# A change to a kernel

A Trainium2 kernel in raw Bass. Each change is traced through the code before it is run; then its result is given, and at the end why.

## The inputs

From the reference program:

~~~python
D_MODEL = 1024
BATCH = 1
SEQ = 1024
DEPTH = 1
N_META = 16
HGRN_HEAD_V = 128
HGRN_WIDTH = D_MODEL // 2
HGRN_HEADS = HGRN_WIDTH // HGRN_HEAD_V
HGRN_EXPAND = 128
HGRN_KDIM = HGRN_HEADS * HGRN_EXPAND
CHUNK = 64
POOL_WINDOWS = (2, 4, 8, 16)
POOL_GROUPS = len(POOL_WINDOWS)
POOL_WIDTH = D_MODEL // 2
POOL_GROUP_DIM = POOL_WIDTH // POOL_GROUPS
D_FF = 2816
CONV_WIDTH = 3
EPS = 1e-6
LOG_FLOOR = 1e-30
SPLITS = (HGRN_KDIM, HGRN_KDIM, HGRN_WIDTH, HGRN_WIDTH, POOL_WIDTH, D_MODEL, D_MODEL)
IN_COLS = sum(SPLITS)
ATT_HEADS = 8
ATT_KV_HEADS = 2
ATT_HEAD_DIM = 64
ATT_GROUP = ATT_HEADS // ATT_KV_HEADS
WINDOW = 128
BLOCK = 128
ML_HEADS = 4
ML_HEAD_DIM = 128
ML_CHUNK = 64
CONV_WIDTH_2 = 4
MEM_LEN = 256
X_HEADS = 4
X_HEAD_DIM = 128
N_GROUPS = 4
EXPERTS_PER_GROUP = 8
N_EXPERTS = N_GROUPS * EXPERTS_PER_GROUP
TOP_K = 2
D_EXPERT = 512
MOE_BLOCK = 128
ATT_Q = ATT_HEADS * ATT_HEAD_DIM
ATT_KV = ATT_KV_HEADS * ATT_HEAD_DIM
ML_W = ML_HEADS * ML_HEAD_DIM
def setup_inputs(seed=0):
    out = dict(first_inputs(seed))
    for name, value in second_inputs(seed + 1).items():
        if name != "x":
            out[name + "_2"] = value
    return out
def setup_inputs(seed=0):
    import zlib
    import numpy as np
    out = dict(_drawn_inputs(seed))
    spreads = {}
    factors = {'ffn_conv_b': 3.187,
     'conv_b_2': 7.349,
     'att_sinks_2': 3.051,
     'norm_att_out_2': 5.505,
     'norm_ml_out_2': 5.01,
     'norm_cross_2': 8.0,
     'norm_mem_2': 8.0,
     'norm_ffn_2': 4.099,
     'b_router_group_2': 5.819,
     'b_router_expert_2': 6.589,
     'norm_final_2': 2.815}
    for name, (base, spread) in spreads.items():
        noise = np.random.default_rng([zlib.crc32(name.encode()), seed]).standard_normal(out[name].shape)
        drawn = base * np.exp(spread * noise) if base else spread * noise
        out[name] = __import__('jax').numpy.asarray(drawn.astype(out[name].dtype))
    for name, factor in factors.items():
        out[name] = (out[name] * factor).astype(out[name].dtype)
    return out
~~~

## The kernel

This version passes the check below. Parts that the changes do not touch are left out, as marked.

~~~python
from contextlib import ExitStack
import concourse.bass as bass
from concourse import mybir
F32 = mybir.dt.float32
F32R = mybir.dt.float32r
I32 = mybir.dt.int32
U32 = mybir.dt.uint32
ALU = mybir.AluOpType
ACT = mybir.ActivationFunctionType
AX = mybir.AxisListType
ds = bass.ds
P = 128
D = 1024
KD = D // P
SEQ = 1024
# ... lines 16 to 20 left out
TAPS = 3
LIVE = SEQ + TAPS - 1
FIRST = WIDE - LIVE
DFF = 2816
KF = DFF // P
# ... lines 26 to 34 left out
LIVES = ((0, 342), (342, 342), (684, 342))
SEQS = ((0, 512), (512, 512))
# ... lines 37 to 48 left out
MAXB = 2 * SEQ // P + NE
PAIRS = 63
ROUTER = NG + NE
def sems(ctx, nc, stage, names):
    return [nc.alloc_semaphore(name=f"{stage}_{n}") for n in names.split()]
# ... lines 54 to 57 left out
def buffer(ctx, nc, name, shape, dt=F32, side="left"):
    return ctx.enter_context(nc.sbuf_tensor(name, shape, dt, side=side))
# ... lines 60 to 92 left out
        self.loaded0, self.loaded1, self.hi_made, self.lo_made = sems(ctx, nc, name, "w_in0 w_in1 w_hi w_lo")
        self.raw, self.hi, self.lo = raw, hi, lo
        self.used = used
# ... lines 96 to 98 left out
    def high(self, act, n, s, round_):
        loads = 16
        act.wait_ge((self.loaded0, self.loaded1)[s], loads * round_ + loads)
        act.wait_ge(self.used, free(n))
        act.copy(self.hi[:, s, :, :], self.raw[:, s, :, :]).then_inc(self.hi_made, 1)
    def low(self, pool, n, s):
        pool.wait_ge(self.hi_made, n + 1)
        pool.tensor_tensor(self.lo[:, s, :, :], self.raw[:, s, :, :], self.hi[:, s, :, :], ALU.subtract).then_inc(self.lo_made, 1)
# ... lines 107 to 125 left out
def stage_load(nc, ctx, A, K, bank, h0, u, h0_dram, v_d, raw, w_in, early):
    (meta_in, gain_in, rows_in, rows_zero, ident_zero, ident_made, eps_made, made, turned, squared, rstd_made, scaled, x_turned, xn_turned, low_kept,
     high_kept, u_hi, u_lo, stored, first_hi, wv_hi, wv_lo, vmm, v_kept, v_out0, v_out1, zeros_made, zeros_out) = sems(
# ... lines 129 to 135 left out
    uh, ul = u
# ... lines 137 to 386 left out
def stage_hgrn_in(nc, ctx, A, K, bank, u, q_d, k_d, lf_d, raw, wh, wl, w_in, early):
    hi_made, lo_made, mm, taken, lb_made, chain, small, fixed, logged, q_out0, q_out1, kf_made, kf_out0, kf_out1 = sems(
# ... lines 389 to 442 left out
            def high(n):
                act.wait_ge(w_in[n % 2], 16 * (n // 2) + 16)
                if n >= 4:
                    act.wait_ge(mm, n - 1)
                act.copy(wh[:, n % 2, :, :], raw[:, n % 2, :, :]).then_inc(hi_made, 1)
# ... lines 448 to 479 left out
            def low(n):
                dve.wait_ge(hi_made, n - 1)
                dve.tensor_tensor(wl[:, n % 2, :, :], raw[:, n % 2, :, :], wh[:, n % 2, :, :], ALU.subtract).then_inc(lo_made, 1)
# ... lines 483 to 530 left out
    (w0, w1, hi_made, lo_made, dmm, kept, sig_out0, sig_out1, pool_chain, pooled, pool_out, pool_in, proj_in) = sems(
        ctx, nc, "g", "w0 w1 hi_made lo_made dmm kept sig_out0 sig_out1 pool_chain pooled pool_out pool_in proj_in")
# ... lines 533 to 680 left out
            def low(n):
                dve.wait_ge(hi_made, n + 1)
                dve.tensor_tensor(wl[:, n % 2, :, :], raw[:, n % 2, :, :], wh[:, n % 2, :, :], ALU.subtract).then_inc(lo_made, 1)
# ... lines 684 to 790 left out
            def high(n):
                act.wait_ge(w_in[n % 2], 16 * (n // 2))
                act.copy(wh[:, n % 2, :, :], raw[:, n % 2, :, :]).then_inc(hi_made, 1)
# ... lines 794 to 842 left out
     mm, b_made, a_made, z_made, z_hi, z_lo, out_in, out_hi_made, out_lo_made) = sems(
# ... lines 844 to 938 left out
            def high(n):
                act.wait_ge(w_in[n % 2], 16 * (n // 2) + 16)
                if n >= 2:
                    act.wait_ge(mm, NP * (n - 1))
                act.copy(wh[:, n % 2, :, :], raw[:, n % 2, :, :]).then_inc(hi_made, 1)
# ... lines 944 to 993 left out
            def low(n):
                dve.wait_ge(hi_made, n + 1)
                dve.tensor_tensor(wl[:, n % 2, :, :], raw[:, n % 2, :, :], wh[:, n % 2, :, :], ALU.subtract).then_inc(lo_made, 1)
# ... lines 997 to 1055 left out
def stage_project(nc, ctx, A, K, bank, name, weights, tiles_in, x, y, acc, splits, h, h_load, raw, w_in, out_raw, wh, wl, first_done, sq):
    mm, kept, squared, added, h_in0, h_in1 = sems(ctx, nc, name, "mm kept squared added h_in0 h_in1")
    h_in = (h_in0, h_in1)
# ... lines 1059 to 1061 left out
    with ExitStack() as inner:
# ... lines 1063 to 1107 left out
        def _(act):
            act.sem_inc(squared, 2)
            def square(n, s):
                act.wait_ge(kept, ready(n))
                act.wait_ge(added, free(n))
                act.activation(sq[:, s, :], y[:, ds(n, 1), 0:cols], ACT.Square).then_inc(squared, 1)
            act.sem_inc(wt.hi_made, 2)
# ... lines 1115 to 1123 left out
        def _(pool):
            pool.sem_inc(added, 2)
            pool.sem_inc(wt.lo_made, 4)
            for n in range(KD):
# ... lines 1128 to 1131 left out
                pool.wait_ge(squared, ready(n))
                if n == 0:
                    pool.tensor_copy(acc[:, :], sq[:, 0, :]).then_inc(added, 1)
# ... lines 1135 to 1153 stand in the diff
    cw, cb = VEC["conv_w"], VEC["conv_b"]
    gain = [vec[:, VEC["mix_post"] + k:VEC["mix_post"] + k + 1] for k in range(KD)]
    after = [vec[:, VEC["ffn_pre"] + k:VEC["ffn_pre"] + k + 1] for k in range(KD)]
    uh, ul = u
    NL = len(LIVES)
# ... lines 1159 to 1166 stand in the diff
    u2, c12, c22 = (t[:, 576 + j * BANK:576 + (j + 1) * BANK] for j in range(3))
    tw = temps[0]
    quads = lambda ap: ap.rearrange("p (k n) -> p k n", k=KH)
    rstd, token = g, acc
    with nc.Block() as block:
        def ring(b, q):
            return b[:, q % 4 // 2, q % 2 * KH:q % 2 * KH + KH, :]
# ... lines 1174 to 1180 stand in the diff
            if n in PLAIN:
                e, half = order(n)[i]
            elif i in (0, 4, 5):
                e, half = ((0, 0), (0, 1), (1, 1))[(0, 4, 5).index(i)]
            else:
                return quads(tw[:, {2: 0, 1: 1, 3: 2, 6: 3}[i], :]), None
            return raw[:, n % 2, e, half * KH:half * KH + KH, :], n
        def released(engine, q):
            n = tile_of(q)
            i = q - first_operand(n)
# ... lines 1191 to 1205 stand in the diff
            else:
# ... lines 1207 to 1213 stand in the diff
                if n >= 2:
                    raw_read(sp, n - 2)
                for e in range(2):
                    sp.dma_start(raw[:, n % 2, e, :, :], sources[e][:, :, n * P:(n + 1) * P]).then_inc(w_in[n % 2], 16)
            def store(n):
                sp.wait_ge(inner_made, n + 1)
# ... lines 1220 to 1222 left out
            for k in range(KD):
                sp.wait_ge(h_made, k + 1)
                sp.dma_start(h_store[:, k, :], h(k)).then_inc(stored, 16)
            load(3)
            store(0)
            for n in range(2, KF):
                if n + 2 < KF:
                    load(n + 2)
                if n == KF - 1:
                    raw_read(sp, n - 1)
                    sp.wait_ge(pmm, PRODUCTS * len(FAST) - 1)
# ... lines 1234 to 1236 left out
            raw_read(sp, KF - 1)
            down.load(sp, 2)
            down.load(sp, 3)
        @block.gpsimd
        def _(pool):
# ... lines 1242 to 1266 stand in the diff
            def three(out, q, k, xh, xl, first, last):
                pe.matmul(out, ring(wh, q)[:, k, :], xh, start=first, stop=False)
                pe.matmul(out, ring(wh, q)[:, k, :], xl, start=False, stop=False)
                return pe.matmul(out, ring(wl, q)[:, k, :], xh, start=False, stop=last)
            def slot(n, e, half):
                return first_operand(n) + order(n).index((e, half))
            def row_tile(n, k):
                for j, (c, w) in enumerate(LIVES):
                    cols = slice(c, c + w)
# ... lines 1276 to 1281 stand in the diff
                m.then_inc(u_used, 1)
# ... lines 1283 to 1289 stand in the diff
                for j, (c, w) in enumerate(HALVES):
                    cols = slice(c, c + w)
                    for k in range(KH):
                        m = three(bank[at[j]][:, 0:w], q, k, uh[row + k][:, cols], ul[row + k][:, cols], k == 0, k == KH - 1)
                m.then_inc(pmm, 1)
            def summed(q, at, j):
                for k in range(KH):
# ... lines 1297 to 1314 stand in the diff
                pe.wait_ge(lo_made, q + 3)
                if m:
                    pe.wait_ge(c22_made, m)
                summed(q + 2, B5, 0)
                pe.wait_ge(lo_made, q + 4)
# ... lines 1320 to 1326 stand in the diff
                pe.wait_ge(lo_made, q + 6)
                if m:
                    pe.wait_ge(c12_made, m)
                summed(q + 5, B3, 3)
                pe.wait_ge(lo_made, q + 7)
                pe.wait_ge(y_read, m + 1)
                for k in range(KH):
# ... lines 1334 to 1340 stand in the diff
                pe.wait_ge(sq_made, k + 1)
# ... lines 1342 to 1366 stand in the diff
            pe.wait_ge(lo_made, first_operand(KF - 1) + 2)
            pe.wait_ge(p1_kept, last)
            pe.wait_ge(c22_made, last)
            column_tile(KF - 1, 0, LIVES, GATE[KF - 1], 0).then_inc(gmm, 1)
            pe.wait_ge(lo_made, first_operand(KF - 1) + 4)
            pe.wait_ge(g_made, last)
            column_tile(KF - 1, 1, SEQS, UP[KF - 1], TAPS - 1).then_inc(down.tail_mm, 1)
        @block.scalar
        def _(act):
            def high(q):
                source, n = operand(q)
                if n is not None:
                    act.wait_ge(w_in[n % 2], 32 * (n // 2) + 32)
                else:
                    m = tile_of(q)
                    act.wait_ge(t_made, made_of(m, {2: 0, 1: 1, 3: 2, 6: 3}[q - first_operand(m)]))
                if q >= 4:
                    released(act, q - 4)
# ... lines 1385 to 1402 stand in the diff
                x.then_inc(g_std, 1)
            def gelu(n):
# ... lines 1405 to 1414 stand in the diff
                    x = act.copy(p1[:, c:c + w], bank[B1[j]][:, 0:w])
                x.then_inc(p1_kept, 1)
                high(q + 4)
                gelu(n - 1)
                for i in range(5, PRODUCTS + 4):
                    high(q + i)
            inverse_root(act, [bank[FIRST_SUMS[j]][:, 0:n] for j, (c, n) in enumerate(LIVES)], [rstd[:, c:c + n] for c, n in LIVES],
# ... lines 1422 to 1424 left out
            for k in range(KD):
                act.wait_ge(h_made, k + 1)
                act.wait_ge(sq_used, free(k))
                act.activation(part[:, k % 2, :], h(k), ACT.Square).then_inc(sq_made, 1)
                act.mul(uh[k], h(k), after[k]).then_inc(u_hi, 1)
            high(4)
            high(5)
            act.wait_ge(sq_used, ready(KD - 1))
# ... lines 1433 to 1457 stand in the diff
            gelu(KF - 2)
            keep_gate(KF - 1)
# ... lines 1460 to 1462 left out
            act.wait_ge(conv3, KF)
            act.activation(part[:, (KF - 1) % 2, 0:SEQ], part[:, (KF - 1) % 2, 0:SEQ], ACT.Gelu_apprx_tanh).then_inc(down.tail_gelu, 1)
        @block.vector
        def _(dve):
            taps = vec[:, cw:cw + TAPS * KF].rearrange("p (j k) -> p j k", j=TAPS)
            def scale(k):
                dve.scalar_tensor_tensor(y[:, k, :], y[:, k, :], gain[k], rstd[:, :], ALU.mult, ALU.mult).then_inc(scaled, 1)
            def add(k):
                dve.wait_ge(scaled, k + 1)
                dve.tensor_tensor(h(k), h(k), y[:, k, :], ALU.add).then_inc(h_made, 1)
            def low(k):
                dve.wait_ge(u_hi, k + 1)
                dve.scalar_tensor_tensor(ul[k], h(k), after[k], uh[k], ALU.mult, ALU.subtract).then_inc(u_lo, 1)
# ... lines 1476 to 1478 left out
            def stream(k):
                dve.wait_ge(stored, 16 * KD)
                dve.wait_ge(u_lo, k + 1)
                dve.wait_ge(sq_made, k + 1)
                dve.scalar_tensor_tensor(h(k), h(k), after[k], token[:, :], ALU.mult, ALU.mult).then_inc(v_made, 1)
            def stream_low(k):
                dve.wait_ge(v_hi, k + 1)
                dve.tensor_tensor(ul[k], h(k), uh[k], ALU.subtract).then_inc(v_lo, 1)
            def sums(kk):
                to = temps[kk % 2]
# ... lines 1489 to 1498 stand in the diff
                dve.tensor_tensor(to[:, 1, :], to[:, 0, :], a0, ALU.subtract).then_inc(s_made, 2)
                dve.wait_ge(s_made, KH * kk + 3)
                dve.tensor_tensor(to[:, 3, :], a1, to[:, 1, :], ALU.subtract).then_inc(s_made, 1)
            def sums_low(kk):
                for j in range(KH):
                    dve.wait_ge(s_hi, KH * kk + j + 1)
                    dve.tensor_tensor(sm[:, kk, 1, j, :], temps[kk % 2][:, j, :], sm[:, kk, 0, j, :], ALU.subtract).then_inc(s_lo, 1)
            def conv(n):
# ... lines 1507 to 1517 stand in the diff
                dve.wait_ge(conv2, n + 1)
# ... lines 1519 to 1534 stand in the diff
                    m = dve.tensor_tensor(half, half, by, ALU.mult)
                m.then_inc(inner_made, 1)
# ... lines 1537 to 1544 stand in the diff
                to, second = quads(tw[:, j, :]), quads(tw[:, (0, 0, 0, 1)[j], :])
                a, b = ((r(1, 0), r(0, 0)), (r(1, 1), second), (r(1, 1), r(1, 0)), (r(0, 1), second))[j]
                if j in (1, 3):
# ... lines 1548 to 1554 stand in the diff
                multiply(n - 1)
                if ahead:
                    combine(n + 1, 0)
                    combine(n + 1, 1)
                dve.wait_ge(pmm, PRODUCTS * m + 3)
                dve.wait_ge(y_read, m + 1)
                dve.wait_ge(inner_made, n)
                dve.tensor_tensor(c12, bank[B5][:, :], u2, ALU.add).then_inc(t3_made, 1)
                dve.wait_ge(pmm, PRODUCTS * m + 4)
                dve.tensor_tensor(u2, bank[B7][:, :], u2, ALU.add).then_inc(t3_made, 1)
                dve.wait_ge(t3_made, 2 * m + 2)
                dve.tensor_tensor(c22, bank[B5][:, :], u2, ALU.add).then_inc(c22_made, 1)
                if ahead:
                    combine(n + 1, 2)
                dve.wait_ge(pmm, PRODUCTS * m + 5)
                for j, (c, w) in enumerate(HALVES):
                    x = dve.tensor_tensor(g[:, c:c + w], bank[B2[j]][:, 0:w], p1[:, c:c + w], ALU.add)
                x.then_inc(g_made, 1)
                if ahead:
                    combine(n + 1, 3)
                dve.wait_ge(pmm, PRODUCTS * m + 6)
                dve.tensor_tensor(c12, bank[B3][:, :], c12, ALU.add).then_inc(c12_made, 1)
# ... lines 1577 to 1621 stand in the diff
            dve.wait_ge(lo_made, first_operand(KF - 1))
            down.sums(dve, 0)
            down.sums(dve, 1)
            conv(KF - 1)
# ... lines 1626 to 1628 left out
HALF_K = KF // 2
# ... lines 1630 to 1639 left out
KEPT_X = ("11",) * 4 + ("00",) * 3
STEPS = PRODUCTS * HALF_K
# ... lines 1642 to 1649 stand in the diff
        self.kept_w = [kept[:, j, :] for j in range(HALF_K)]
        self.kept_x = [kept[:, HALF_K + j, :] for j in range(HALF_K)]
# ... lines 1652 to 1655 left out
        self.first_q = first_operand(KF - 1) + 4
# ... lines 1657 to 1668 left out
    def transfers(self, step):
# ... lines 1670 to 1684 left out
        ahead = step - (5 * HALF_K + 5)
        if 0 <= ahead < HALF_K:
# ... lines 1687 to 1690 left out
    def by_dve(self, step):
        return step // HALF_K in LOW_BY_DVE
# ... lines 1693 to 1698 stand in the diff
            sp.wait_ge(self.x_lo, step - 3)
        if step < HALF_K:
            n = HALF_K + step
# ... lines 1702 to 1704 left out
    def weight_source(self, name, i, step, at):
        return self.kept_w[step % HALF_K] if name == KEPT_W[i] else self.piece(step, at)
    def row_source(self, name, i, step):
        return self.kept_x[step % HALF_K] if name == KEPT_X[i] else self.piece(step, 1)
# ... lines 1709 to 1718 left out
    def sums(self, dve, step):
        i = step // HALF_K
        dve.wait_ge(self.w_in[step % 4], self.landed(step))
        if self.is_sum(step, 0):
# ... lines 1723 to 1725 left out
            dve.tensor_tensor(self.t[step % 2], self.weight_source(a, i, step, 0), self.weight_source(b, i, step, 1), op).then_inc(self.t_made, 1)
        if self.is_sum(step, 1):
            a, b, op = COMBOS[i][1]
            if step >= 2:
                dve.wait_ge(self.x_lo, step - 1)
            dve.tensor_tensor(self.s[step % 2], self.row_source(a, i, step), self.row_source(b, i, step), op).then_inc(self.s_made, 1)
    def weights_high(self, act, step):
        if self.is_sum(step, 0):
            act.wait_ge(self.t_made, self.count(step, 0))
# ... lines 1735 to 1741 stand in the diff
    def rows_high(self, act, step):
        if self.is_sum(step, 1):
            act.wait_ge(self.s_made, self.count(step, 1))
# ... lines 1745 to 1751 stand in the diff
        engine.wait_ge(self.w_hi, step + 1)
        engine.tensor_tensor(self.ring(self.wl, step).rearrange("p k n -> p (k n)"), self.weight_raw(step),
                           self.ring(self.wh, step).rearrange("p k n -> p (k n)"), ALU.subtract).then_inc(made, 1)
    def rows_low(self, dve, step):
# ... lines 1756 to 1762 stand in the diff
        return y[4 * c + p][:, t * BANK:(t + 1) * BANK]
# ... lines 1764 to 1766 left out
    with nc.Block() as block:
        @block.sync
        def _(sp):
            d.load(sp, 4)
            d.load(sp, 5)
            sp.wait_ge(tail_made, 2)
            sp.dma_start(d.hid_d[KF - 1], part[:, last, 0:SEQ]).then_inc(d.hid_out[last], 16)
            for step in range(6, STEPS):
                if step == HALF_K:
                    sp.wait_ge(d.hid_out[0], 16 * HALF_K)
                d.load(sp, step)
                k = step - 5 * HALF_K
                if 0 <= k < KD:
                    sp.dma_start(h[:, k, :], h_load[:, k, :]).then_inc(h_in, 16)
            sp.wait_ge(h_in, 16 * KD)
        @block.tensor
        def _(pe):
            def free_bank(i, p):
# ... lines 1785 to 1788 left out
                if i == 3:
                    pe.wait_ge(folded, p + 1)
                if i == 4:
                    pe.wait_ge(folded, 4 + p + 1)
                if i == 5:
                    pe.wait_ge(folded, 8 + 2 * p + 2)
                if i == 6:
                    pe.wait_ge(folded, 16 + p + 1)
            for step in range(STEPS):
# ... lines 1798 to 1801 left out
                pe.wait_ge(d.x_lo, step + 1)
                for p in range(4):
# ... lines 1804 to 1808 left out
                    m = pe.matmul(out, wl[:, p, :], xh, start=False, stop=j == HALF_K - 1)
                    if j == HALF_K - 1:
# ... lines 1811 to 1819 stand in the diff
                pe.matmul(bank[4 + half][:, :], K["ones"][:, :], acc[:, half * BANK:(half + 1) * BANK], start=True, stop=half == 0)
            for p in range(4):
                pe.wait_ge(squared, 12 + p + 1)
                pe.matmul(bank[5][:, :], K["ones"][:, :], sqs[:, p, :], start=False, stop=p == 3)
        @block.vector
        def _(dve):
            def fold(c, t, p, i, op):
                dve.tensor_tensor(quarter(c, t, p), quarter(c, t, p), bank_of(i, p)[:, :], op).then_inc(folded, 1)
            def evict(i, p):
                dve.wait_ge(mm, 4 * i + p + 1)
                if i == 1:
                    dve.wait_ge(copied, 4 + p + 1)
                    fold(0, 0, p, i, ALU.add)
                elif i == 2:
                    dve.wait_ge(copied, 8 + p + 1)
                    fold(1, 1, p, i, ALU.add)
                elif i == 3:
                    fold(0, 1, p, i, ALU.add)
                    dve.wait_ge(folded, p + 1)
                    fold(0, 0, p, i, ALU.subtract)
                elif i == 4:
                    dve.wait_ge(copied, 12 + p + 1)
# ... lines 1842 to 1915 left out
def stage_in2(nc, ctx, A, K, bank, y, h, h_store, u, qa, ka, va, qk, vm, og, cols, dist, sinks, rows_d):
    (gin0, gin1, w0, w1, misc, g_hi, g_lo, g_used, gmm, sig_made, g_kept, hi_made, lo_made, mm, taken, conv, conv_used, cleared,
     gates_made, rturned, act_rows, rows, aturned, cols_made, rows_out, made, logs, rstd_made, scaled, h_made, sq_made, sq_used, u_hi, u_lo, logs2,
     rstd2, turned2, rcol_made, stored) = sems(
# ... lines 1920 to 1931 left out
    uh, ul = u
    with ExitStack() as inner:
# ... lines 1934 to 1947 left out
        rstd, token = va[:, 1:, :].rearrange("p c t -> p (c t)"), ka[:, P:P + SEQ]
# ... lines 1949 to 2086 left out
            def high(n):
                act.wait_ge(w_in[n % 2], LOADS[n])
                if n < 2:
                    act.wait_ge(gmm, NB)
                else:
                    act.wait_ge(mm, n - 1)
                act.copy(slot(wh, n), slot(raw, n)).then_inc(hi_made, 1)
# ... lines 2094 to 2149 left out
            def low(n):
                dve.wait_ge(hi_made, n + 1)
                dve.tensor_tensor(slot(wl, n), slot(raw, n), slot(wh, n), ALU.subtract).then_inc(lo_made, 1)
# ... lines 2153 to 2260 left out
    (scored, logit, maxed, exped, root, turned, pt_kept, pvmm, small, spread, inverse_kept, scaled, sq_made, sums, logs, rstd_made, placed) = sems(
        ctx, nc, "a", "scored logit maxed exped root turned pt_kept pvmm small spread inverse_kept scaled sq_made sums logs rstd_made placed")
# ... lines 2263 to 2274 left out
    S, T = bank[0:2], bank[2:4]
# ... lines 2276 to 2723 left out
    (w_hi, w_lo, mm, made, u_hi, squared, added, x_hi, x_lo, x_used, first_lo, ha_low, ha_high, hb_low, hb_high) = sems(
        ctx, nc, "wo2", "w_hi w_lo mm made u_hi squared added x_hi x_lo x_used first_lo ha_low ha_high hb_low hb_high")
# ... lines 2726 to 2728 left out
    after = [vec[:, VEC["norm_cross"] + k:VEC["norm_cross"] + k + 1] for k in range(KD)]
# ... lines 2730 to 2824 left out
            def high(n):
                loads = OUT2_LOADS * (n // 2 + 1) if n < TILES else OUT2_LOADS * KD + 16
                act.wait_ge(w_in[n % 2], loads)
                act.wait_ge(mm, free(n))
                act.copy(wh[:, n % 2, :], raw[:, n % 2, :]).then_inc(w_hi, 1)
# ... lines 2830 to 2850 left out
            def low(n):
                pool.wait_ge(w_hi, n + 1)
                pool.tensor_tensor(wl[:, n % 2, :], raw[:, n % 2, :], wh[:, n % 2, :], ALU.subtract).then_inc(w_lo, 1)
# ... lines 2854 to 2866 left out
def stage_cross(nc, ctx, A, K, bank, h, uh, ul, acc, mk, mv, raw, first_hi, first_lo, w_in, wr, br, router_gain):
    (hi_made, lo_made, qmm, q_kept, summed, logs, rstd_made, scales_made, scored, maxed, negmax, exped, inverted, probs, turned,
     pt_kept, omm, co_hi, co_lo, wmm, h_made, router_in) = sems(
# ... lines 2870 to 2877 left out
    with ExitStack() as inner:
# ... lines 2879 to 2915 left out
        def _(pe):
# ... lines 2917 to 2947 left out
            def project(e, t):
# ... lines 2949 to 2960 left out
                w_hi, w_lo = outputs(wh[t // 2])[:, :, c:c + P], outputs(wl[t // 2])[:, :, c:c + P]
                x_hi, x_lo = ([u[:, 0, 2 * j + e, :] for j in range(4)] for u in (uh, ul))
# ... lines 2963 to 3057 left out
            def high(n):
                act.wait_ge(w_in[n % 2], OUT2_LOADS * KD + 16 * (n // 2 + 1))
                if n >= 4:
                    act.wait_ge(qmm, n + 1)
                act.copy(wh[n % 4], raw[:, n % 2, :]).then_inc(hi_made, 1)
# ... lines 3063 to 3109 left out
def stage_route(nc, ctx, A, K, bank, h, gates, assigned, token, table, xn_d, wr, br, gain, raw, pieces_in):
    (turned, x_kept, x_half, lmm, squared, roots, xn_made, stored_a, stored_b, stored_c, stored_d, rmm, cnt, iotas, rows, act_rows, marked, weighed, listed, lt_kept, l_turned) = sems(
        ctx, nc, "r", "turned x_kept x_half lmm squared roots xn_made stored_a stored_b stored_c stored_d rmm cnt iotas rows act_rows marked weighed listed lt_kept l_turned")
    ident, ones, eps, lower = (K[n] for n in ("ident", "ones", "eps", "lower"))
    stored = (stored_a, stored_b, stored_c, stored_d)
# ... lines 3115 to 3119 left out
    with ExitStack() as inner:
# ... lines 3121 to 3130 left out
        both = buffer(inner, nc, "r_both", [P, NB + 1, NE])
        before = buffer(inner, nc, "r_before", [P, NB, NE])
# ... lines 3133 to 3135 left out
        sm = buffer(inner, nc, "r_small", [P, 10, NB])
# ... lines 3137 to 3367 left out
def stage_experts(nc, ctx, A, K, bank, assigned, token, table, xn_d, y_d, raw, pieces_in, h, gates, out):
# ... lines 3369 to 3372 left out
    gathered, stored = (g0, g1), (s0, s1)
    all_stored, gain_in, first, mixed, squared, normed, out_stored = sems(ctx, nc, "o2", "all_stored gain_in first mixed squared normed out_stored")
    loaded = sems(ctx, nc, "o2", " ".join(f"in{r}" for r in range(RAW)))
    ident, eps = K["ident"], K["eps"]
    with ExitStack() as inner:
# ... lines 3378 to 3435 left out
        def _(pool):
            pool.sem_inc(y_stored, 2)
            loops = pool.value_load(table[0:1, PAIRS:PAIRS + 1], min_val=NE // 2 - 1, max_val=MAXB // 2 - 1)
            def index(g, to_, s, from__, b):
                pool.tensor_copy(to_[:, s:s + 1], from__[:, ds(b, 1)]).then_inc(index_made, 1)
                pool.wait_ge(index_made, g)
# ... lines 3442 to 3559 left out
            def high(turn, r, q, fresh=False):
                n = RAW * turn + r
                act.wait_ge(pieces_in[r], 16 * turn + 16)
                if not fresh:
                    act.wait_ge(used, n - SPLIT + 1)
                act.copy(wh[:, q, :], raw[:, r, :]).then_inc(hi_made, 1)
# ... lines 3566 to 3619 left out
            def low(turn, r, q):
                dve.wait_ge(hi_made, RAW * turn + r + 1)
                dve.tensor_tensor(wl[:, q, :], raw[:, r, :], wh[:, q, :], ALU.subtract).then_inc(lo_made, 1)
# ... lines 3623 to 3684 left out
def program(nc, A, out):
# ... lines 3686 to 3696 left out
    with ExitStack() as ctx:
        K = constants(ctx, nc)
        buffer(ctx, nc, "edge", [P, 2 * LINE - 8], side="right")
        bank = [ctx.enter_context(nc.psum_tensor(f"bank{j}", [P, BANK], F32)) for j in range(8)]
        before = nc.snapshot_sems()
# ... lines 3702 to 3733 left out
        with ffn:
# ... lines 3735 to 3737 left out
            with ExitStack() as squared:
# ... lines 3739 to 3752 left out
                sm = buffer(squared, nc, "f_sums", [P, KD // 2, 2, KD // 2, BANK], F32R)
# ... lines 3754 to 3759 left out
                token = buffer(ctx, nc, "token", [P, MAXB + 2], I32, side="right")
# ... lines 3761 to 3785 left out
        with memory:
            uh, ul = (buffer(memory, nc, n, [P, 2, KD, BANK], F32R) for n in ("u_cross_hi", "u_cross_lo"))
# ... lines 3788 to 3822 left out
~~~

## The check

Each version is built for the chip and then run in the instruction-level simulator with its race detector on. The run must end, and the outputs must be finite and agree with the reference within bounds. A version can fail by a data race, a semaphore race, a deadlock, NaN or inf, wrong values, a read of memory that it has not written, or a refusal by the build. The simulator fills memory that was never written with NaN and refuses most reads of bytes that still belong to an earlier tile.

## Change 1, to the kernel above

~~~diff
--- before.py
+++ after.py
@@ -1135,19 +1135,20 @@
                 else:
                     pool.wait_ge(added, ready(n - 1))
                     pool.tensor_tensor(acc[:, :], acc[:, :], sq[:, n % 2, :], ALU.add).then_inc(added, 1)
-PLAIN = (0, 1, 2, KF - 1)
+PLAIN = (0, 1, 2, 3, KF - 1)
+FAST_FROM = 4
 QUARTERS = ((0, 0), (1, 0), (0, 1), (1, 1))
 IN_TURN = ((0, 0), (0, 1), (1, 0), (1, 1))
 PRODUCTS = 7
 HALVES = ((0, 258), (258, 256))
 def first_operand(n):
-    return 4 * n if n < 3 else 12 + PRODUCTS * (n - 3)
+    return 4 * n if n < FAST_FROM else 4 * FAST_FROM + PRODUCTS * (n - FAST_FROM)
 def stage_ffn(nc, ctx, A, K, bank, y, acc, h, h_store, u, hid_d, hid_out, raw, w_in, wh, wl, g, t, part, down_raw, sm, down):
     (hi_made, lo_made, gmm, umm, pmm, g_kept, g_std, conv1, conv2, conv3, gelu_made, weighed, inner_made, logs, rstd_made, scaled,
-     h_made, sq_made, sq_used, u_hi, u_lo, u_used, logs2, rstd2, stored, v_made, v_hi, v_lo, v_lo2, s_made, s_hi, s_lo, s_lo2,
+     h_made, sq_made, sq_used, u_hi, u_lo, u_used, logs2, rstd2, stored, v_made, v_hi, v_lo, s_made, s_hi, s_lo,
      t_made, p1_kept, y_read, t3_made, c22_made, c12_made, c21_made, g_made) = sems(
         ctx, nc, "f", "hi_made lo_made gmm umm pmm g_kept g_std conv1 conv2 conv3 gelu_made weighed inner_made logs rstd_made scaled "
-        "h_made sq_made sq_used u_hi u_lo u_used logs2 rstd2 stored v_made v_hi v_lo v_lo2 s_made s_hi s_lo s_lo2 "
+        "h_made sq_made sq_used u_hi u_lo u_used logs2 rstd2 stored v_made v_hi v_lo s_made s_hi s_lo "
         "t_made p1_kept y_read t3_made c22_made c12_made c21_made g_made")
     vec, ones, eps = K["vec"], K["ones"], K["eps"]
     sources = [ffn_source(A, e) for e in range(2)]
@@ -1159,8 +1160,8 @@
     KH = KD // 2
     FAST = [n for n in range(KF) if n not in PLAIN]
     B1, B2, B3, B4, B5, B6, B7 = (0, 1), (5, 6), 7, 2, 3, 2, 4
-    GATE = {0: (0, 1, 2), 1: (5, 6, 7), 2: (2, 3, 4), KF - 1: (0, 1, 3)}
-    UP = {0: (3, 4), 1: (0, 1), 2: (5, 6), KF - 1: (4, 5)}
+    GATE = {0: (0, 1, 2), 1: (5, 6, 7), 2: (2, 3, 4), 3: (0, 1, 7), KF - 1: (0, 1, 3)}
+    UP = {0: (3, 4), 1: (0, 1), 2: (5, 6), 3: (5, 6), KF - 1: (4, 5)}
     A_COLS, B_COLS = slice(2, 2 + BANK), slice(2 + BANK, LIVE)
     temps = [down_raw[:, :, :].rearrange("p s (j c) -> p (s j) c", j=2), t[:, 0:4 * BANK].rearrange("p (j c) -> p j c", c=BANK)]
     p1 = t[:, 0:LIVE - BANK]
@@ -1174,7 +1175,7 @@
         def order(n):
             return QUARTERS if n < 2 else IN_TURN
         def tile_of(q):
-            return q // 4 if q < 12 else 3 + (q - 12) // PRODUCTS
+            return q // 4 if q < 4 * FAST_FROM else FAST_FROM + (q - 4 * FAST_FROM) // PRODUCTS
         def operand(q):
             n = tile_of(q)
             i = q - first_operand(n)
@@ -1191,15 +1192,14 @@
             if n < 2:
                 engine.wait_ge(u_used, KD * n + (KH if i < 2 else KD))
             elif n in PLAIN:
-                index = 1 if n == 2 else 2
                 if i < 2:
-                    engine.wait_ge(gmm, 2 + index)
+                    engine.wait_ge(gmm, PLAIN.index(n) + 1)
                 else:
-                    engine.wait_ge(umm, index)
+                    engine.wait_ge(umm, std(n))
             else:
-                engine.wait_ge(pmm, PRODUCTS * (n - 3) + i + 1)
+                engine.wait_ge(pmm, PRODUCTS * (n - FAST_FROM) + i + 1)
         def made_of(n, j):
-            return 4 * (n - 3) + j + 1
+            return 4 * (n - FAST_FROM) + j + 1
         def raw_read(engine, n):
             if n in PLAIN:
                 engine.wait_ge(lo_made, first_operand(n) + 4)
@@ -1207,7 +1207,7 @@
                 engine.wait_ge(lo_made, first_operand(n) + 6)
                 engine.wait_ge(t_made, made_of(n, 3))
         def std(n):
-            return PLAIN.index(n)
+            return PLAIN.index(n) - 1
         @block.sync
         def _(sp):
             def load(n):
@@ -1242,25 +1242,8 @@
             def low(q):
                 pool.wait_ge(hi_made, q + 1)
                 pool.tensor_tensor(ring(wl, q), operand(q)[0], ring(wh, q), ALU.subtract).then_inc(lo_made, 1)
-            def stream_low(k):
-                pool.wait_ge(v_hi, k + 1)
-                pool.tensor_tensor(ul[k], h(k), uh[k], ALU.subtract).then_inc(v_lo2, 1)
-            def sums_low(kk):
-                for j in range(KH):
-                    pool.wait_ge(s_hi, KH * kk + j + 1)
-                    pool.tensor_tensor(sm[:, kk, 1, j, :], temps[kk % 2][:, j, :], sm[:, kk, 0, j, :], ALU.subtract).then_inc(s_lo2, 1)
             pool.wait_ge(lo_made, 4)
-            for q in (4, 5, 6, 7):
-                low(q)
-            for k in range(2, KD):
-                stream_low(k)
-            low(8)
-            low(9)
-            sums_low(0)
-            low(10)
-            low(11)
-            sums_low(2)
-            for q in range(12, first_operand(KF - 1) + 4):
+            for q in range(4, first_operand(KF - 1) + 4):
                 low(q)
         @block.tensor
         def _(pe):
@@ -1276,6 +1259,8 @@
                     m = three(bank[GATE[n][j]][:, 0:w], slot(n, 0, k // KH), k % KH, uh[k][:, cols], ul[k][:, cols], k == 0, k == KD - 1)
                 if k == KD - 1:
                     m.then_inc(gmm, 1)
+                if n == 1 and k == 0:
+                    pe.wait_ge(g_kept, 1)
                 for j, (c, w) in enumerate(SEQS):
                     cols = slice(TAPS - 1 + c, TAPS - 1 + c + w)
                     m = three(bank[UP[n][j]][:, 0:w], slot(n, 1, k // KH), k % KH, uh[k][:, cols], ul[k][:, cols], k == 0, k == KD - 1)
@@ -1283,7 +1268,11 @@
             def column_tile(n, e, splits, banks, shift):
                 for j, (c, w) in enumerate(splits):
                     cols = slice(shift + c, shift + c + w)
+                    if n == 2 and e == 0 and j == 1:
+                        pe.wait_ge(inner_made, 1)
                     for k in range(KD):
+                        if n == 2 and e == 0 and j == 0:
+                            pe.wait_ge(v_lo, k + 1)
                         m = three(bank[banks[j]][:, 0:w], slot(n, e, k // KH), k % KH, uh[k][:, cols], ul[k][:, cols], k == 0, k == KD - 1)
                 return m
             def whole(q, at, row):
@@ -1297,18 +1286,16 @@
                     m = three(bank[at][:, :], q, k, sm[:, k, 0, j, :], sm[:, k, 1, j, :], k == 0, k == KH - 1)
                 m.then_inc(pmm, 1)
             def seven(n):
-                m, q = n - 3, first_operand(n)
+                m, q = n - FAST_FROM, first_operand(n)
                 pe.wait_ge(lo_made, q + 1)
                 if m == 0:
-                    pe.wait_ge(inner_made, 2)
+                    pe.wait_ge(g_std, 2)
                 else:
                     pe.wait_ge(p1_kept, m)
                 whole(q, B1, 0)
                 pe.wait_ge(lo_made, q + 2)
                 if m == 0:
-                    pe.wait_ge(g_std, 2)
-                    pe.wait_ge(s_lo, 2 * KH)
-                    pe.wait_ge(s_lo2, 2 * KH)
+                    pe.wait_ge(s_lo, 4 * KH)
                 else:
                     pe.wait_ge(c21_made, m)
                 summed(q + 1, B6, 1)
@@ -1320,7 +1307,7 @@
                 summed(q + 3, B7, 2)
                 pe.wait_ge(lo_made, q + 5)
                 if m == 0:
-                    pe.wait_ge(inner_made, 3)
+                    pe.wait_ge(inner_made, 4)
                 else:
                     pe.wait_ge(g_made, m)
                 whole(q + 4, B2, KH)
@@ -1334,7 +1321,6 @@
                     row = KH + k
                     last = three(bank[B4][:, :], q + 6, k, uh[row][:, B_COLS], ul[row][:, B_COLS], k == 0, k == KH - 1)
                 last.then_inc(pmm, 1)
-            pe.wait_ge(lo_made, 4)
             pe.wait_ge(logs, NL)
             pe.sem_inc(sq_used, 2)
             for k in range(KD):
@@ -1342,25 +1328,27 @@
                 for j, (c, n) in enumerate(LIVES):
                     m = pe.matmul(bank[5 + j][:, 0:n], ones[:, :], part[:, k % 2, c:c + n], start=k == 0, stop=k == KD - 1)
                 m.then_inc(sq_used, 1)
+                if k == 0:
+                    pe.wait_ge(lo_made, 4)
                 pe.wait_ge(u_lo, k + 1)
                 row_tile(0, k)
             pe.wait_ge(logs2, NL)
             pe.wait_ge(lo_made, 6)
-            pe.wait_ge(g_kept, 1)
             for k in range(KD):
-                if k < 2:
-                    pe.wait_ge(v_lo, k + 1)
-                else:
-                    pe.wait_ge(v_lo2, k - 1)
                 if k == KH:
                     pe.wait_ge(lo_made, 8)
                 row_tile(1, k)
             pe.wait_ge(lo_made, 10)
-            pe.wait_ge(inner_made, 1)
             column_tile(2, 0, LIVES, GATE[2], 0).then_inc(gmm, 1)
             pe.wait_ge(lo_made, 12)
-            pe.wait_ge(g_std, 1)
+            pe.wait_ge(g_kept, 2)
             column_tile(2, 1, SEQS, UP[2], TAPS - 1).then_inc(umm, 1)
+            pe.wait_ge(lo_made, 14)
+            pe.wait_ge(inner_made, 2)
+            column_tile(3, 0, LIVES, GATE[3], 0).then_inc(gmm, 1)
+            pe.wait_ge(lo_made, 16)
+            pe.wait_ge(inner_made, 3)
+            column_tile(3, 1, SEQS, UP[3], TAPS - 1).then_inc(umm, 1)
             for n in FAST:
                 seven(n)
             last = len(FAST)
@@ -1385,18 +1373,17 @@
                 act.copy(ring(wh, q), source).then_inc(hi_made, 1)
             def stream_high(k):
                 act.wait_ge(v_made, k + 1)
-                act.wait_ge(u_used, k + 1)
+                act.wait_ge(u_used, KD + k + 1)
                 act.copy(uh[k], h(k)).then_inc(v_hi, 1)
             def sums_high(kk):
                 for j in range(KH):
                     act.wait_ge(s_made, 4 * KH if kk == KH - 1 else KH * kk + j + 1)
                     if kk >= 2:
-                        act.wait_ge(v_lo, 2)
-                        act.wait_ge(v_lo2, KD - 2)
+                        act.wait_ge(v_lo, KD)
                         act.wait_ge(s_made, 2 * KH)
                     act.copy(sm[:, kk, 0, j, :], temps[kk % 2][:, j, :]).then_inc(s_hi, 1)
             def keep_gate(n):
-                act.wait_ge(gmm, std(n) + 1)
+                act.wait_ge(gmm, std(n) + 2)
                 act.wait_ge(conv3, n)
                 for j, (c, w) in enumerate(LIVES):
                     x = act.copy(g[:, c:c + w], bank[GATE[n][j]][:, 0:w])
@@ -1405,10 +1392,10 @@
                 act.wait_ge(conv3, n + 1)
                 act.activation(part[:, n % 2, 0:SEQ], part[:, n % 2, 0:SEQ], ACT.Gelu_apprx_tanh).then_inc(gelu_made, 1)
             def fast(n):
-                m, q = n - 3, first_operand(n)
+                m, q = n - FAST_FROM, first_operand(n)
                 act.wait_ge(pmm, PRODUCTS * m + 1)
                 if m == 0:
-                    act.wait_ge(s_lo, 2 * KH)
+                    act.wait_ge(s_lo, 4 * KH)
                 else:
                     act.wait_ge(g_made, m)
                 for j, (c, w) in enumerate(HALVES):
@@ -1433,25 +1420,31 @@
             inverse_root(act, [bank[5 + j][:, 0:n] for j, (c, n) in enumerate(LIVES)], [token[:, c:c + n] for c, n in LIVES],
                          eps[:, 0:1], logs2, rstd2)
             act.preload_act_table(ACT.Gelu_apprx_tanh)
-            stream_high(0)
-            stream_high(1)
             high(6)
             high(7)
-            for k in range(2, KD):
+            for k in range(3):
                 stream_high(k)
+            gelu(0)
+            stream_high(3)
             high(8)
             high(9)
-            gelu(0)
-            sums_high(0)
-            keep_gate(1)
+            for k in range(4, KD):
+                stream_high(k)
             high(10)
             high(11)
+            sums_high(0)
+            gelu(1)
+            keep_gate(2)
             sums_high(1)
-            gelu(1)
+            high(12)
+            high(13)
+            gelu(2)
             sums_high(2)
             sums_high(3)
-            keep_gate(2)
-            for q in range(12, 16):
+            keep_gate(3)
+            high(14)
+            high(15)
+            for q in range(16, 20):
                 high(q)
             for n in FAST:
                 fast(n)
@@ -1489,10 +1482,8 @@
                 a0, b0, a1, b1 = h(kk)[:, A_COLS], h(kk)[:, B_COLS], h(KH + kk)[:, A_COLS], h(KH + kk)[:, B_COLS]
                 if kk == 0:
                     dve.wait_ge(v_made, KD)
-                if kk == 2:
-                    dve.wait_ge(s_lo2, KH)
-                if kk == 3:
-                    dve.wait_ge(s_lo, KH)
+                if kk >= 2:
+                    dve.wait_ge(s_lo, KH * (kk - 1))
                 dve.tensor_tensor(to[:, 0, :], b0, b1, ALU.add).then_inc(s_made, 1)
                 dve.tensor_tensor(to[:, 2, :], a0, b0, ALU.subtract)
                 dve.wait_ge(s_made, KH * kk + 1)
@@ -1507,11 +1498,13 @@
                 p = part[:, n % 2, 0:SEQ]
                 if n >= 2:
                     dve.wait_ge(hid_out[n % 2], 16 * (n // 2))
-                if n in PLAIN[1:]:
+                if n < 2:
+                    dve.wait_ge(g_kept, n + 1)
+                elif n in PLAIN:
                     dve.wait_ge(g_std, std(n))
-                elif n:
-                    dve.wait_ge(g_made, n - 2)
-                    dve.wait_ge(c21_made, n - 2)
+                else:
+                    dve.wait_ge(g_made, n - FAST_FROM + 1)
+                    dve.wait_ge(c21_made, n - FAST_FROM + 1)
                 dve.tensor_scalar(p, g[:, 0:SEQ], taps[:, 0, n:n + 1], vec[:, n + cb:n + cb + 1], ALU.mult, ALU.add).then_inc(conv1, 1)
                 dve.wait_ge(conv1, n + 1)
                 dve.scalar_tensor_tensor(p, g[:, 1:SEQ + 1], taps[:, 1, n:n + 1], p, ALU.mult, ALU.add).then_inc(conv2, 1)
@@ -1519,16 +1512,15 @@
                 dve.scalar_tensor_tensor(p, g[:, 2:SEQ + 2], taps[:, 2, n:n + 1], p, ALU.mult, ALU.add).then_inc(conv3, 1)
             def multiply(n):
                 dve.wait_ge(gelu_made, n + 1)
-                if n == 0:
-                    dve.tensor_tensor(part[:, 0, 0:SEQ], part[:, 0, 0:SEQ], token[:, TAPS - 1:LIVE], ALU.mult).then_inc(weighed, 1)
-                    dve.wait_ge(weighed, 1)
                 if n < 2:
+                    dve.tensor_tensor(part[:, n, 0:SEQ], part[:, n, 0:SEQ], token[:, TAPS - 1:LIVE], ALU.mult).then_inc(weighed, 1)
+                    dve.wait_ge(weighed, n + 1)
                     dve.wait_ge(u_used, KD * n + KD)
                 elif n in PLAIN:
-                    dve.wait_ge(umm, std(n) - 1)
+                    dve.wait_ge(umm, std(n))
                 else:
-                    dve.wait_ge(c12_made, n - 2)
-                    dve.wait_ge(c22_made, n - 2)
+                    dve.wait_ge(c12_made, n - FAST_FROM + 1)
+                    dve.wait_ge(c22_made, n - FAST_FROM + 1)
                 for j, (c, w) in enumerate(SEQS):
                     half = part[:, n % 2, c:c + w]
                     by = bank[UP[n][j]][:, 0:w] if n in PLAIN else (c12, c22)[j]
@@ -1537,8 +1529,8 @@
             def combine(n, j):
                 if j == 0:
                     dve.wait_ge(w_in[n % 2], 32 * (n // 2) + 32)
-                if n == 3:
-                    dve.wait_ge(s_lo2, 2 * KH)
+                if n == FAST_FROM:
+                    dve.wait_ge(s_lo, 4 * KH)
                 else:
                     dve.wait_ge(lo_made, first_operand(n - 1) + (2, 1, 3, 6)[j] + 1)
                 r = lambda e, half: raw[:, n % 2, e, half * KH:half * KH + KH, :]
@@ -1548,7 +1540,7 @@
                     dve.wait_ge(t_made, made_of(n, (0, 0, 0, 1)[j]))
                 dve.tensor_tensor(to, a, b, ALU.subtract).then_inc(t_made, 1)
             def fast(n, ahead):
-                m = n - 3
+                m = n - FAST_FROM
                 dve.wait_ge(pmm, PRODUCTS * m + 2)
                 dve.wait_ge(p1_kept, m + 1)
                 dve.tensor_tensor(u2, bank[B6][:, :], p1[:, 2:LIVE - BANK], ALU.add).then_inc(y_read, 1)
@@ -1577,45 +1569,58 @@
                 dve.wait_ge(pmm, PRODUCTS * m + 7)
                 dve.tensor_tensor(g[:, LIVE - BANK:LIVE], bank[B4][:, :], u2, ALU.add).then_inc(c21_made, 1)
                 conv(n)
+            def keep_gate(n):
+                dve.wait_ge(gmm, n + 1)
+                if n:
+                    dve.wait_ge(conv3, n)
+                for j, (c, w) in enumerate(LIVES):
+                    x = dve.tensor_tensor(g[:, c:c + w], bank[GATE[n][j]][:, 0:w], token[:, c:c + w], ALU.mult)
+                x.then_inc(g_kept, 1)
             dve.wait_ge(rstd_made, NL)
             scale(0)
             add(0)
             for q in range(4):
                 first_low(q)
+            low(0)
             for k in range(1, KD):
                 scale(k)
-                if k == 1:
-                    low(0)
                 add(k)
                 if k > 1:
                     low(k - 1)
             low(KD - 1)
             dve.wait_ge(rstd2, NL)
             dve.wait_ge(h_made, KD)
-            stream(0)
+            keep_gate(0)
+            for k in range(4):
+                stream(k)
+            conv(0)
+            stream(4)
+            stream(5)
             stream_low(0)
-            dve.wait_ge(gmm, 1)
-            for j, (c, w) in enumerate(LIVES):
-                m = dve.tensor_tensor(g[:, c:c + w], bank[GATE[0][j]][:, 0:w], token[:, c:c + w], ALU.mult)
-            m.then_inc(g_kept, 1)
-            stream(1)
+            stream(6)
             stream_low(1)
-            for k in range(2, KD):
-                stream(k)
-            dve.wait_ge(g_kept, 1)
-            conv(0)
+            stream(7)
+            for k in range(2, 5):
+                stream_low(k)
+            multiply(0)
+            for k in range(5, KD):
+                stream_low(k)
+            keep_gate(1)
+            conv(1)
             sums(0)
-            multiply(0)
             sums(1)
-            conv(1)
+            multiply(1)
+            sums_low(0)
             sums_low(1)
+            conv(2)
             sums(2)
-            multiply(1)
+            multiply(2)
             sums(3)
+            sums_low(2)
             sums_low(3)
             for j in range(4):
-                combine(3, j)
-            conv(2)
+                combine(FAST_FROM, j)
+            conv(3)
             for n in FAST:
                 fast(n, n + 1 in FAST)
             multiply(KF - 2)
@@ -1642,8 +1647,8 @@
 LOW_BY_DVE = (0, 1, 6)
 class Down:
     def __init__(self, ctx, nc, w, hid_d, hid_out, raw, sums, kept, x, wh, wl):
-        (self.t_made, self.s_made, self.w_hi, self.w_lo_dve, self.w_lo_pool, self.x_hi, self.x_lo, self.used, self.tail_mm, self.tail_gelu) = sems(
-            ctx, nc, "d", "t_made s_made w_hi w_lo_dve w_lo_pool x_hi x_lo used tail_mm tail_gelu")
+        (self.t_made, self.s_made, self.w_hi, self.w_lo_dve, self.w_lo_pool, self.x_hi, self.x_lo, self.used, self.mm, self.tail_mm, self.tail_gelu) = sems(
+            ctx, nc, "d", "t_made s_made w_hi w_lo_dve w_lo_pool x_hi x_lo used mm tail_mm tail_gelu")
         self.w_in = sems(ctx, nc, "d", "w_in0 w_in1 w_in2 w_in3")
         self.w, self.hid_d, self.hid_out = w, hid_d, hid_out
         self.raw, self.wh, self.wl = raw, wh, wl
@@ -1693,6 +1698,12 @@
     def weights_ready(self, engine, step):
         made = self.w_lo_dve if self.by_dve(step) else self.w_lo_pool
         engine.wait_ge(made, sum(self.by_dve(n) == self.by_dve(step) for n in range(step + 1)))
+    def multiplied(self, engine, step):
+        i, j = divmod(step, HALF_K)
+        if j == HALF_K - 1:
+            engine.wait_ge(self.mm, 4 * (i + 1))
+        else:
+            engine.wait_ge(self.used, (HALF_K - 1) * i + j + 1)
     def load(self, sp, step):
         if step >= 4:
             self.weights_ready(sp, step - 4)
@@ -1735,7 +1746,7 @@
         else:
             act.wait_ge(self.w_in[step % 4], self.landed(step))
         if step >= 4:
-            act.wait_ge(self.used, step - 3)
+            self.multiplied(act, step - 4)
         elif step >= 2:
             act.wait_ge(self.tail_mm, 1)
         act.copy(self.ring(self.wh, step).rearrange("p k n -> p (k n)"), self.weight_raw(step)).then_inc(self.w_hi, 1)
@@ -1745,7 +1756,7 @@
         else:
             act.wait_ge(self.w_in[step % 4], self.landed(step))
         if step >= 5:
-            act.wait_ge(self.used, step - 4)
+            self.multiplied(act, step - 5)
         act.copy(self.xh[step % 5], self.row_raw(step)).then_inc(self.x_hi, 1)
     def weights_low(self, engine, step):
         made = self.w_lo_dve if self.by_dve(step) else self.w_lo_pool
@@ -1756,7 +1767,8 @@
         dve.wait_ge(self.x_hi, step + 1)
         dve.tensor_tensor(self.xl[step % 5], self.row_raw(step), self.xh[step % 5], ALU.subtract).then_inc(self.x_lo, 1)
 def stage_down(nc, ctx, K, bank, d, part, y, acc, sqs, h, h_load):
-    mm, copied, folded, squared, added, h_in, tail_made = sems(ctx, nc, "d", "mm copied folded squared added h_in tail_made")
+    copied, folded, squared, added, h_in, tail_made = sems(ctx, nc, "d", "copied folded squared added h_in tail_made")
+    mm = d.mm
     UP_LAST = (4, 5)
     last = (KF - 1) % 2
     def quarter(c, t, p):
@@ -1811,9 +1823,6 @@
                         m.then_inc(mm, 1)
                 if j < HALF_K - 1:
                     m.then_inc(d.used, 1)
-                else:
-                    pe.wait_ge(mm, 4 * (i + 1))
-                    pe.sem_inc(d.used, 1)
             pe.wait_ge(added, 12)
             pe.wait_ge(folded, 28)
             for half in range(2):
~~~

### Trace

1. Hunks in order.
 - PLAIN gains tile 3. FAST_FROM=4 enters `first_operand`. v_lo2 and s_lo2 go.
 - GATE[3]=(0,1,7) and UP[3]=(5,6) are new. `tile_of`, `released`, `made_of` and `std` are re-indexed.
 - Pool loses `stream_low` and `sums_low` and only runs `low(4..)`.
 - PE: tile 1 runs on unstreamed u, with g_kept, v_lo and inner_made waits moved, and tile 3 is added.
 - Scalar: `stream_high` waits on KD+k+1; the order of the head changes.
 - Vector: `keep_gate(0)` and `keep_gate(1)` scale by token; all low parts are here; new order.
 - Down: `mm` moves into the class, and the `used` increment on the last j is dropped in favour of `multiplied`.

2. Indices. first_operand(3)=12, (4)=16, (5)=23, (21)=16+7*17=135. tile_of(15)=3, tile_of(16)=4, tile_of(135)=4+119//7=21. FAST has 17 tiles. std gives 1, 2, 3 for tiles 2, 3, 21. gmm reaches 1, 2, 3, 4 and then 5; Scalar's `keep_gate` waits std+2 = 3, 4, 5, which agrees. umm reaches 1 and 2, and `released` and `multiply` ask for 1 and 2. Tile 21 does not increment umm, but no printed call releases tile 21 through it. The indices hold.

3. Does tile 1 get the right scale? It now multiplies the unstreamed uh, ul, as tile 0 does. `keep_gate(1)` multiplies its gate by token, and `multiply` for n<2 multiplies part by `token[:, TAPS - 1:LIVE]`, then waits weighed n+1 (1, 2). Both branches carry the factor once. Tiles 2 and on read streamed u without it. The values agree.

4. Can streaming overwrite u under tile 1? `stream_high(k)` waits u_used KD+k+1, which `row_tile(1,k)` posts after its last matmul. `stream_low(k)` waits v_hi k+1. Column tile 2 at j=0 waits v_lo k+1 for every k before reading uh[k], ul[k]; later j follow. h(k) is rewritten by `stream` only after stored, u_lo and sq_made. Closed.

5. Banks. Tile 0 uses 0,1,2 and 3,4; the square sums use 5,6,7.
 - Tile 1 gate takes 5,6,7 after logs2, and its up part takes 0,1 after the g_kept 1 wait inside `row_tile` at k=0, still ahead of those matmuls.
 - Tile 2 gate: bank 2 was released by g_kept 1; banks 3,4 come at j≥1 after inner_made 1, where `multiply(0)` has read them. Its up part takes 5,6 after g_kept 2.
 - Tile 3 gate: 0,1 after inner_made 2, bank 7 released by g_kept 2. Its up part takes 5,6 after inner_made 3.
 - Tile 4: B1=(0,1) after g_std 2. Banks 2,3,4 were read by `keep_gate(2)`, bank 7 by `keep_gate(3)`, both inside g_std 2. B2=(5,6) waits inner_made 4, which `multiply(3)` in Vector's fast(4) posts before needing pmm 3.
 The Trainium skill's PSUM page makes simultaneous use of one bank and quadrant by two engines an error; each handover here has a wait.

6. Removed PE wait `lo_made 4` at the head: it now stands after the k=0 square sums and before `row_tile(0,0)`. The square sums read only ones and part, guarded by sq_made, so nothing loses cover.

7. Buffer g. `keep_gate(0)` overwrites rstd (g is rstd) after h_made KD, so each scale is complete. conv(0) waits g_kept 1; `keep_gate(1)` waits conv3 1; conv(1) waits g_kept 2. Scalar's `keep_gate(2)` waits conv3 2 and `keep_gate(3)` conv3 3. fast(4) writes g after `multiply(3)`, whose gelu_made 4 needs conv3 4. Part: conv(2) waits hid_out[0] 16 and conv(3) hid_out[1] 16.

8. temps and sm. `sums(2)` waits s_lo 4 and `sums(3)` s_lo 8; both low parts precede them on Vector. `combine(4,·)` and Scalar's write of p1 wait s_lo 16, the total of four calls of 4. PE's first `summed` waits 16 too. `sums_high(2)` keeps its v_lo KD and s_made 8 guards, and its s_made 9 comes from `sums(2)`, after `multiply(1)` has read token. Whether sm[1] lies over token cannot be told: the allocation lines are left out. sm[0] and sm[1] carry no printed guard of that kind.

9. Is there a cycle?
 - Scalar: high(6), high(7) need u_used 8. stream_high(0..2) need PE tile 1, which needs g_kept 1; Vector posts that before `stream(0)`. gelu(0) needs conv(0), after `stream(3)`.
 - stream_high(3) needs u_used 12, and high(8), high(9) the same. Vector's `stream_low(4)` needs v_hi 5, which needs `stream(4)`, already issued. `multiply(0)` needs gelu(0).
 - `keep_gate(1)` needs gmm 2. Scalar high(10), high(11) need u_used 16; sums_high(0) follows `sums(0)`; gelu(1) needs conv(1). `multiply(1)` then runs; `sums_low(1)` needs sums_high(1), behind `keep_gate(2)` on gmm 3, which needs lo_made 10, v_lo 8 and inner_made 1, all past.
 - conv(2) needs g_std 1 and store(0). high(12), high(13) need gmm 3 and load(3) (lo_made 8). gelu(2), `multiply(2)` with umm 1, sums_high(2) and (3) follow. `keep_gate(3)` needs gmm 4: lo_made 14, inner_made 2.
 - high(14), high(15) need umm 1; PE's up part of tile 3 needs lo_made 16, inner_made 3. high(17) needs combine(4,1), which needs load(4) on lo_made 12. high(18) needs umm 2. No cycle forms.

10. Down. used now rises 10 per group of 11. `multiplied(step)`: step 0 waits used 1, step 9 used 10, step 10 mm 4, step 11 used 11, step 21 mm 8. PE posts exactly these, and the Trainium skill's TensorE page says matmuls complete in program order, so the last one's increment covers the earlier ones. The name d_mm is allocated once, since stage_down drops its own. A further reader of used in left-out lines cannot be seen.

11. first_q moves from 142 to 139, so the ring slot changes from 2 to 3. Tile 21 holds 135..138, slots 3,0,1,2, so step 0 at slot 3 follows the last reuse in turn, if the hidden ring uses first_q, as its name and the printed assignment suggest.

12. No definite fault has been met. The riskiest new access is PE's tile 2 gate on banks 3 and 4 with freshly streamed u; it closes through `pe.wait_ge(inner_made, 1)` and `pe.wait_ge(v_lo, k + 1)`. The residual doubt is the overlays in unprinted lines. The forecast is a pass.

Verdict before the run: it passes the check (chance of passing: 83 in 100).

### Result

The version passed the check. It also gave the right result on a Trainium2 chip.

## Why change 1 passed

A near version failed with a data race:

~~~text
PsumBankConflict: PSUM bank conflict (core 0): Activation READ(bank2) and the earlier PE WRITE(bank2) both use PSUM bank 2, partitions 0-31, and nothing orders them: the earlier instruction is PE instruction #4568 and engine Activation is only synchronized with PE instructions through #4544.
Prior Instruction I-7884 :  PE Matmult out=[dt.float32@bank2_set:[[512, 128], [1, 342]]] in=[dt.float32r@u_ffn_hi_set+7678:[[8704, 128], [1, 342]], dt.float32r@f_w_lo_set+896:[[2048, 128], [1, 128]]] start_tensor_calc=False stop_tensor_calc=True tile_size=(128, 128) tile_position=(0, 0) 
[cut]
~~~

From that version to this one:

~~~diff
--- before.py
+++ after.py
@@ -1384,5 +1384,5 @@
                     act.copy(sm[:, kk, 0, j, :], temps[kk % 2][:, j, :]).then_inc(s_hi, 1)
             def keep_gate(n):
-                act.wait_ge(gmm, std(n) + 1)
+                act.wait_ge(gmm, std(n) + 2)
                 act.wait_ge(conv3, n)
                 for j, (c, w) in enumerate(LIVES):
~~~

The easiest place to break is Scalar's `keep_gate`, because both the order of tiles and the meaning of `std(n)` moved. Vector now keeps the gates of tiles 0 and 1. The PE posts `gmm` to 1, 2, 3, 4 and 5 for tiles 0, 1, 2, 3 and 21. `std(n)` is `PLAIN.index(n) - 1`, so 1, 2 and 3 for tiles 2, 3 and 21, and `act.wait_ge(gmm, std(n) + 2)` gives 3, 4 and 5: each tile's own increment.

The near version has `std(n) + 1`, so it waits for 2, 3 and 4, one tile early. Its message shows Scalar reading bank 2 against a PE write 342 columns wide. `GATE[2]` begins with bank 2. The offset 896 in `f_w_lo` is 7*128, the last block of operand 9, which is tile 2's second gate half; so this is the last matmul of tile 2's first gate bank. Scalar was ordered only through PE instruction #4544. The gap to #4568 is 24, as many as the 8*3 matmuls of that bank, which fits an order that ends with tile 1; and `gmm` 2, all that the near version's wait asks for, is posted by tile 1's gate.

The rule comes from the message, and the Trainium skill's PSUM page agrees: two engines on one bank and quadrant need an order.

The trace in hindsight. The forecast was right. Step 2 decided it: it counted `gmm` to 5 and set `keep_gate`'s waits at 3, 4, 5, the very count that the near version misses. Step 5 leaned on it when it let `g_std 2` release banks 2, 3, 4 and 7. Step 12 named `inner_made` and `v_lo` on tile 2's gate as the riskiest access; the near run shows the read on Scalar's side. Steps 8, 10 and 11 rested partly on left-out lines: where `sm` lies, other readers of `used`, and the ring slots after 139. The passing check under the race detector settles those doubts for the checker. On the chip, the run shows a right result.

To carry over. When a change moves tiles between engines or re-bases an index such as `std(n)`, list the producer's increments tile by tile and check that each consumer's wait equals its own tile's count, not the one before.
